# A change to a kernel

A Trainium2 kernel in raw Bass. Each change is traced through the code before it is run; then its result is given, and at the end why.

## The inputs

From the reference program:

~~~python
D_MODEL = 1024
BATCH = 1
SEQ = 512
DEPTH = 1
N_HEADS = 16
HEAD_DIM = 64
N_KV = 4
HPG = N_HEADS // N_KV
ATTN_DIM = N_HEADS * HEAD_DIM
KV_DIM = N_KV * HEAD_DIM
CMP_BLOCK = 32
CMP_STRIDE = 16
CMP_HIDDEN = 256
SEL_BLOCK = 64
N_SEL = 16
WINDOW = 512
Q_BLOCK = 128
FORCE_BONUS = 1e4
LRU_WIDTH = 1024
LRU_BLOCKS = 16
LRU_BW = LRU_WIDTH // LRU_BLOCKS
CONV_W = 4
LRU_C = 8.0
D_FF = -(-8 * D_MODEL // 768) * 256
IN_DIM = ATTN_DIM + 6 * KV_DIM + 3 * N_HEADS + 2 * LRU_WIDTH + 2 * D_MODEL
EPS = 1e-6
DEPTH_2 = 2
CHUNK = 64
QBLK = 128
POOL_WIDTH = D_MODEL
POOL_GROUPS = 4
POOL_GROUP = POOL_WIDTH // POOL_GROUPS
POOL_WINDOWS = (2, 4, 8, 16)
DIFF_QK_DIM = 128
DIFF_V_DIM = 2 * DIFF_QK_DIM
DIFF_HEADS = D_MODEL // DIFF_V_DIM
DIFF_QK_WIDTH = DIFF_HEADS * 2 * DIFF_QK_DIM
DIFF_V_WIDTH = DIFF_HEADS * DIFF_V_DIM
ROT_DIM = DIFF_QK_DIM // 4
ROPE_THETA = 500000.0
N_BRANCHES = 2
IN_WIDTH = POOL_WIDTH + 2 * DIFF_QK_WIDTH + DIFF_V_WIDTH + N_BRANCHES * D_MODEL
def setup_inputs(seed=0):
    out = dict(first_inputs(seed))
    for name, value in second_inputs(seed + 1).items():
        if name != "x":
            out[name + "_2"] = value
    return out
def setup_inputs(seed=0):
    import zlib
    import numpy as np
    out = dict(_drawn_inputs(seed))
    spreads = {}
    factors = {'norm1_g': 4.325,
     'q_norm_g': 8.0,
     'k_norm_g': 8.0,
     'cmp_pos_k': 8.0,
     'cmp_b1_k': 8.0,
     'cmp_b2_k': 21.795,
     'cmp_b1_v': 23.353,
     'cmp_b2_v': 8.0,
     'lru_ba': 8.0,
     'lru_bi': 8.0,
     'norm2_g': 3.099,
     'norm1_g_2': 2.991,
     'q_norm_g_2': 7.037,
     'k_norm_g_2': 6.734,
     'lam_k1_2': 3.096,
     'subln_g_2': 35.154,
     'pool_scale_2': 5.596,
     'norm2_g_2': 3.45}
    for name, (base, spread) in spreads.items():
        noise = np.random.default_rng([zlib.crc32(name.encode()), seed]).standard_normal(out[name].shape)
        drawn = base * np.exp(spread * noise) if base else spread * noise
        out[name] = __import__('jax').numpy.asarray(drawn.astype(out[name].dtype))
    for name, factor in factors.items():
        out[name] = (out[name] * factor).astype(out[name].dtype)
    return out
~~~

## The kernel

This version passes the check below. Parts that the changes do not touch are left out, as marked.

~~~python
from contextlib import ExitStack
import numpy as np
import concourse.bass as bass
from concourse import mybir
F32 = mybir.dt.float32
F32R = mybir.dt.float32r
ALU = mybir.AluOpType
ACT = mybir.ActivationFunctionType
AX = mybir.AxisListType
P = 128
T = 512
TT = T // P
D = 1024
KT = D // P
EPS = 1e-6
HEADS, HD, GROUPS = 16, 64, 4
NBLK, STRIDE, BLOCK = 31, 16, 32
HID = 256
DFF = 2816
FT = DFF // P
HEADS2, QK2, V2 = 4, 128, 256
LAYERS = 2
# ... lines 23 to 25 left out
C_KV, C_CMP, C_Q, C_LRU, C_MIX, C_WO, C_GU, C_DN, C_B2 = np.cumsum(
    [0, 12, 8, 8, 32, 16, 8, 44, 24]).tolist()
L_QKV, L_U, L_PW, L_GAB, L_WO, L_GU, L_DN, C_LAYER = np.cumsum(
    [0, 24, 8, 4, 16, 8, 44, 24]).tolist()
C_ALL = C_B2 + LAYERS * C_LAYER
T_IN, T_KV, T_CMP, T_Q, T_LRU, T_MIX, T_WO, T_GU, T_DN, T_B2 = np.cumsum(
    [0, 8, 12, 4, 8, 32, 16, 8, 44, 8]).tolist()
U_QKV, U_U, U_PW, U_GAB, U_WO, U_GU, U_DN, T_LAYER = np.cumsum(
    [0, 24, 8, 8, 16, 8, 44, 8]).tolist()
CONST = {}
# ... lines 36 to 82 left out
    at = CONST["edge"].start
# ... lines 84 to 93 left out
        self.sem, self.names = sem, {x: i for i, x in enumerate(names)}
    def at(self, n, name=None):
        return n * len(self.names) + (len(self.names) if name is None else self.names[name] + 1)
# ... lines 97 to 108 left out
def build(nc, a, out):
    with ExitStack() as ctx:
# ... lines 111 to 123 left out
        xT = keep(KT, T)
# ... lines 125 to 138 left out
        small = keep(64)
# ... lines 140 to 150 left out
        attnT = pl(2, KT, T, dt=F32R)
# ... lines 152 to 218 left out
        mix2 = pl(2, KT, T, dt=F32R)
# ... lines 220 to 227 left out
        yout = pl(TT, D)
        pl = Plan()
        hid = pl(2, FT, T, dt=F32R)
# ... lines 231 to 235 left out
        psA = pb("psA", 2, T)
        psS = pb("psS", 2, T)
        psT = pb("psT", 3, T)
        psO = pb("psO", T)
        ident, ones, blk = con[:, CONST["ident"]], con[:, CONST["ones"]], con[:, CONST["blk"]]
# ... lines 241 to 243 left out
        drained = steps("tile_drained", ["all"])
# ... lines 245 to 254 left out
        res_dve = steps("residual_vector", ["lo", "sum"])
# ... lines 256 to 310 left out
        mx_dve = steps("mix_vector", ["sum", "lo"])
        ff_act = steps("ffn_scalar", ["silu", "hi"])
        ff_dve = steps("ffn_vector", ["product", "lo"])
        ly_dve = steps("layer_vector", ["copy", "gains", "sub", "products", "diff", "lambda"])
        ly_pe = steps("layer_sums", ["sum"])
        ly_act = steps("layer_scalar", ["exp"])
# ... lines 317 to 333 left out
        m2_dve = steps("mix2_vector", ["pool", "attn", "sum", "lo"])
        ou_pe = steps("output_transposed", ["all"])
        ou_act = steps("output_copied", ["all"])
# ... lines 337 to 340 left out
        def settled(engine):
            engine.sem_inc(settles, 1)
# ... lines 343 to 353 left out
        def _(sp):
# ... lines 355 to 377 left out
            def rows(dst, r0, src, cols=slice(0, P)):
# ... lines 379 to 402 left out
            for dst, src in ((gwraw[:, :, :], w_in.rearrange("(k p) n -> p k n", p=P)[:, :, 2560:2608]),
# ... lines 404 to 408 left out
                sp.dma_start(dst, src).then_inc(g_in, 16)
                gd += 1
            assert gd == G_DMAS
            stage(C_KV + 4, 8, lambda i, s: halves(i * (2 * GROUPS * HD) + D + (2 + s // 2) * GROUPS * HD + s % 2 * HD, 2 * HD),
                  dst=to_half)
# ... lines 414 to 440 left out
            with sp.Fori(0, LAYERS) as l:
# ... lines 442 to 444 left out
                c0 = l * C_LAYER + C_B2
# ... lines 446 to 457 left out
        def _(pool):
            def split(c, rnd, s):
# ... lines 460 to 465 left out
                nc.gpsimd.tensor_tensor(w[:, 0], wraw[:, s], ones[:, 0:1].broadcast_to([P, KT * P]), ALU.mult).then_inc(wsplit.sem, 1)
                pool.wait_ge(wsplit.sem, wsplit.at(c, "hi"))
                nc.gpsimd.tensor_tensor(w[:, 1], wraw[:, s], hi_f(w[:, 0]), ALU.subtract).then_inc(wsplit.sem, 1)
# ... lines 469 to 474 left out
            def bias_of(n, hd, c=False):
                h = CONST["slope"].start + n + 8 * hd
                dst, name = (cbias, "cdist") if c else (bias, "dist")
                dist = con[:, CONST[name]]
                nc.gpsimd.tensor_tensor(dst[:, hd, :], dist, con[:, h:h + 1].broadcast_to(list(dist.shape)), ALU.mult).then_inc(b_pool.sem, 1)
            def query_lo(n):
                pool.wait_ge(b_pool.sem, b_pool.at(n, "head1" if n == 0 else "compressed1"))
                for hd in range(2):
                    rows = slice(hd * HD, (hd + 1) * HD)
                    pool.wait_ge(qi_act.sem, qi_act.at(n, f"head{hd}"))
                    nc.gpsimd.tensor_tensor(qz[rows, hd, 1, :], h_t[rows, :], hi_f(qz[rows, hd, 0, :]), ALU.subtract).then_inc(ql_pool.sem, 1)
# ... lines 486 to 505 left out
                    pool.wait_ge(um_dve.sem, um_dve.at(4 * n + 3, "max3"))
                    bias_of(n + 1, 1)
                if n < 5:
                    split_query(n + 3)
# ... lines 510 to 534 stand in the diff
                if kts[0] == 0:
                    if n < 2:
                        pe.wait_ge(drained.sem, drained.at(T_CMP + n))
                    else:
                        pe.wait_ge(cm_dve.sem, cm_dve.at(n - 2, "add"))
                    pe.wait_ge(wsplit.sem, wsplit.at(C_Q + n))
                for kt in kts:
                    i = three(psA[:, n % 2, :], lambda h: wsp[:, n % 2, h, kt, :], lambda h: xg[:, h, kt, :], kt == 0, kt == KT - 1, True)
                if kts[-1] == KT - 1:
                    i.then_inc(used.sem, 1)
            def query_sums(n):
                pe.wait_ge(qs_act.sem, qs_act.at(n))
                mm(psA[:, n % 2, :], blk, h_sq[:, :], start=True, stop=True).then_inc(q_pe.sem, 1)
# ... lines 548 to 595 left out
            def c_values(n, hd):
                pe.wait_ge(cl_dve.sem, cl_dve.at(n))
                three(psO[:, :], lambda h: vc[:, h, n // 4, :], lambda h: PTc[h][:, :], False, True, True).then_inc(cv_pe.sem, 1)
# ... lines 599 to 622 left out
            for n in range(8):
                U, last, ahead = 4 * n, n == 7, n < 6
                unit(U, *[(query, n + 2, range(4))] * ahead)
                unit(U + 1, (c_transposes, n), *[(query, n + 2, range(4, 8))] * ahead)
                c_values(n, 0)
                unit(U + 2, *[(c_scores, n + 1)] * (not last))
                unit(U + 3, *[(query_sums, n + 2)] * ahead)
                c_values(n, 1)
# ... lines 631 to 640 stand in the diff
                i.then_inc(used.sem, 1)
            def free(t):
# ... lines 643 to 651 stand in the diff
                return i
            def norm(k, n):
                pe.wait_ge(res_dve.sem, res_dve.at(n))
                mm(psO[:, :], ones, acc[:, :], start=True, stop=True).then_inc(nm_pe.sem, 1)
            def headnorm(n, sums, w=T):
                pe.wait_ge(hn_act.sem, hn_act.at(n, "square"))
                mm(psO[:, 0:w], sums, h_sq[:, 0:w], start=True, stop=True).then_inc(hn_pe.sem, 1)
            def headnorm2(n, x):
# ... lines 660 to 662 left out
                mm(psO[:, :], ones, sq[:, x % 2, :], start=True, stop=True).then_inc(h2_pe.sem, 1)
# ... lines 664 to 685 left out
            def products2(n):
                pe.wait_ge(a2_dve.sem, a2_dve.at(n, "lo"))
                for d in range(2):
                    for kt in range(TT):
                        w = T - kt * P
                        i = three(psS[:, d, kt * P:T], lambda h: vtok2[:, h, kt, d * P:(d + 1) * P],
                                  lambda h: PT2[:, h, PT_AT[kt]:PT_AT[kt] + w], kt == 0, kt == TT - 1, True)
                i.then_inc(a2_pe.sem, 1)
            def sums2(n):
                pe.wait_ge(a2_act.sem, a2_act.at(n, "square1"))
                mm(psT[:, 2, :], ones, Pm2[:, 1, 0:T], start=True, stop=False)
                mm(psT[:, 2, :], ones, Pm2[:, 1, T:2 * T], start=False, stop=True).then_inc(a2_pe.sem, 1)
            pe.wait_ge(c_in, 16)
            pe.wait_ge(g1_in, 16)
            nc.tensor.transpose(psT[:, 0, 0:KT], prow0[0:KT, :], con[0:KT, 0:KT]).then_inc(su_pe.sem, 1)
            for f in range(KT):
                if f % 4 == 0:
                    pe.wait_ge(x_in[f // 4], 16)
                if f >= 2:
                    free(f)
# ... lines 706 to 714 stand in the diff
            nc.tensor.transpose(psS[:, 1, 0:PAR_N], prow[0:PAR_N, :], con[0:PAR_N, 0:PAR_N]).then_inc(su_pe.sem, 1)
            nc.tensor.transpose(psS[:, 1, 256:256 + 2 * PAR2_N], prow2[0:2 * PAR2_N, :],
                                con[0:2 * PAR2_N, 0:2 * PAR2_N]).then_inc(su_pe.sem, 1)
            pe.wait_ge(cg_dve.sem, cg_dve.at(0, "gw_lo"))
            for kt in range(KT):
                i = three(psS[0:48, 0, :], lambda h: gw[:, h, kt, :], lambda h: xg[:, h, kt, :], kt == 0, kt == KT - 1)
            i.then_inc(cg_pe.sem, 1)
            def v_transposes(n):
                src = kvraw[:, (6, 7, 10, 11)[n], :]
                for t in range(TT):
                    i = nc.tensor.transpose(psT[:, n % 3, t * P:(t + 1) * P], src[:, t * P:(t + 1) * P], ident)
                i.then_inc(vt_pe.sem, 1)
            pe.wait_ge(drained.sem, drained.at(T_KV + 11))
# ... lines 728 to 738 left out
            for kv, bank in enumerate((psA, psS)):
                for s in range(4):
# ... lines 741 to 743 left out
                    chunk(C_CMP + 4 * kv + s, s, bank[:, m, 0:160].rearrange("p (g n) -> p g n", n=32),
                          lambda h, kt: E[:, kv, h, :, half * KT + kt:half * KT + kt + 249:8],
                          first=half == 0, last=half == 1)
# ... lines 747 to 754 left out
            def compressed():
                pe.wait_ge(drained.sem, drained.at(T_CMP + 3))
# ... lines 757 to 767 left out
            attention_pe(pe, free, three, compressed, compressed_norm)
            pe.wait_ge(lw_dve.sem, lw_dve.at(0))
            with pe.Fori(0, KT) as m:
                c, t = C_LRU + m * 4, T_LRU + m * 4
                for s in range(3):
                    proj(c + s, t + s, s)
                pe.wait_ge(lr_dve.sem, lr_dve.at(m, "w1"))
                for w in range(2):
                    three(psS[:, w, :], lambda h: bd[:, h, w, :], lambda h: xcr[:, h, :], True, True).then_inc(lr_pe.sem, 1)
                proj(c + 3, t + 3, 3, lambda h, kt: attnT[:, h, kt, :])
            with pe.Fori(0, KT // 2) as i:
                for s in range(4):
                    src = lruT if s % 2 else xg
# ... lines 781 to 797 stand in the diff
                values2(n0, 1)
                with pe.Fori(0, HEADS2 - 1) as h:
                    n = l * HEADS2 + h
                    c, t = c0 + h * 6 + 6, t0 + h * 6 + 6
                    proj(c, t, 0)
                    scores2(n)
                    proj(c + 1, t + 1, 1)
                    headnorm2(n + 1, 0)
                    proj(c + 2, t + 2, 2)
                    transposes2(n)
                    headnorm2(n + 1, 1)
                    proj(c + 3, t + 3, 3)
# ... lines 810 to 824 left out
                proj(c + 3, t + 3, 3)
                sums2(n)
                for m in range(4, KT):
                    proj(c + m, t + m, m)
                pe.wait_ge(up_dve.sem, up_dve.at(l))
                for g in range(4):
                    c, t = c0 + (L_PW + g), t0 + (U_PW + 2 * g)
                    pe.wait_ge(wsplit.sem, wsplit.at(c))
                    for m in range(2):
                        free(t + m)
                        for k in range(2):
                            i = three(psA[:, m, :], lambda x: wsp[:, g % SPLIT, x, 2 * k + m, :],
                                      lambda x: mix2[:, x, 2 * g + k, :], k == 0, k == 1)
                    i.then_inc(used.sem, 1)
# ... lines 839 to 852 stand in the diff
            v = nc.vector
            count = [0]
            def link(i):
                i.then_inc(su_dve.sem, 1)
                count[0] += 1
                dve.wait_ge(su_dve.sem, count[0])
            def drain(c, t, s, dst):
                dve.wait_ge(used.sem, used.at(c))
                v.scalar_tensor_tensor(dst, psA[:, s % 2, :], -0.5, c_rs[:, :], ALU.mult, ALU.mult).then_inc(drained.sem, 1)
            def flat(b):
                return b[:, :, :, :].rearrange("p h k t -> p h (k t)")
            def residual(n, m, s, gain, add, c=None):
                x = xT[:, :, :].rearrange("p k t -> p (k t)")[:, bass.ds(m * T, T)]
                g2 = flat(xg)
                if add:
                    dve.wait_ge(used.sem, used.at(c))
                    v.tensor_tensor(x, x, psA[:, s, :], ALU.add).then_inc(drained.sem, 1)
                dve.wait_ge(res_act.sem, res_act.at(n, "hi"))
                v.scalar_tensor_tensor(g2[:, 1, bass.ds(m * T, T)], x, gain, hi_f(g2[:, 0, bass.ds(m * T, T)]),
                                       ALU.mult, ALU.subtract).then_inc(res_dve.sem, 1)
                if not add and n:
                    dve.wait_ge(res_dve.sem, res_dve.at(n - 1))
                dve.wait_ge(res_act.sem, res_act.at(n, "square"))
                v.tensor_tensor(acc[:, :], acc[:, :], sq[:, s, :], ALU.add).then_inc(res_dve.sem, 1)
            def norm(k):
                dve.wait_ge(nm_act.sem, nm_act.at(k))
                v.scalar_tensor_tensor(n_b[:, :], psO[:, :], D * EPS, n_r2[:, :], ALU.add, ALU.mult).then_inc(nm_dve.sem, 1)
                dve.wait_ge(nm_dve.sem, nm_dve.at(k, "newton"))
                v.scalar_tensor_tensor(c_rs[:, :], n_b[:, :], 3.0, n_r0[:, :], ALU.subtract, ALU.mult).then_inc(nm_dve.sem, 1)
                v.memset(acc[:, :], 0.0).then_inc(nm_dve.sem, 1)
                dve.wait_ge(nm_dve.sem, nm_dve.at(k))
                settled(dve)
            def headnorm(n, src, gain, dst_lo, dst_hi, dim, w=T):
                dve.wait_ge(hn_act.sem, hn_act.at(n, "root2"))
                v.scalar_tensor_tensor(n_b[:, 0:w], psO[:, 0:w], dim * EPS, n_r2[:, 0:w], ALU.add, ALU.mult).then_inc(hn_dve.sem, 1)
                dve.wait_ge(hn_dve.sem, hn_dve.at(n, "newton"))
                v.scalar_tensor_tensor(n_b[:, 0:w], n_b[:, 0:w], 3.0, n_r0[:, 0:w], ALU.subtract, ALU.mult).then_inc(hn_dve.sem, 1)
                dve.wait_ge(hn_dve.sem, hn_dve.at(n, "scale"))
                v.scalar_tensor_tensor(h_t[:, 0:w], src, gain, n_b[:, 0:w], ALU.mult, ALU.mult).then_inc(hn_dve.sem, 1)
                dve.wait_ge(hn_act.sem, hn_act.at(n, "hi"))
                v.tensor_tensor(dst_lo, h_t[:, 0:w], hi_f(dst_hi), ALU.subtract).then_inc(hn_dve.sem, 1)
            def pcol(name, i=0):
                return par[:, PAR[name].start + i:PAR[name].start + i + 1]
            def setup_copy(f):
                dve.wait_ge(su_pe.sem, 2 + f)
                v.tensor_copy(xT[:, f, :], psA[:, f % 2, :]).then_inc(drained.sem, 1)
            v.memset(small[:, 60:61], EPS).then_inc(eps_in.sem, 1)
# ... lines 900 to 917 left out
            v.tensor_tensor(gw[:, 1], gwraw[:, :, :], hi_f(gw[:, 0]), ALU.subtract).then_inc(cg_dve.sem, 1)
            for kv in range(2):
                dve.wait_ge(su_dve.sem, count[0])
                v.tensor_tensor(w2[:, kv, 1], w2raw[:, kv], hi_f(w2[:, kv, 0]), ALU.subtract).then_inc(cg_dve.sem, 1)
            def blocks(n):
                kv, x = n // 2, n % 2
                dve.wait_ge(e_act.sem, e_act.at(n, "hi"))
                v.tensor_tensor(Et[:, 1], kvraw[:, n, :], hi_f(Et[:, 0]), ALU.subtract).then_inc(e_dve.sem, 1)
# ... lines 926 to 929 left out
            for n in range(12):
                drain(C_KV + n, T_KV + n, n, kvraw[:, n, :])
# ... lines 932 to 942 left out
            v.scalar_tensor_tensor(gsc[0:48, :], psS[0:48, 0, :], -0.5, c_rs[0:48, :], ALU.mult, ALU.mult).then_inc(cg_dve.sem, 1)
# ... lines 944 to 946 left out
            def value_lo(n):
                br, x = n // 2, n % 2
                dve.wait_ge(vt_act.sem, vt_act.at(n))
                v.tensor_tensor(vtok[:, br, 1, :, x * P:(x + 1) * P], psT[:, n % 3, :].rearrange("p (k d) -> p k d", d=P),
                                hi_f(vtok[:, br, 0, :, x * P:(x + 1) * P]), ALU.subtract).then_inc(vt_dve.sem, 1)
# ... lines 952 to 1034 left out
            def out_lo(n, hd):
                rows = slice(hd * HD, (hd + 1) * HD)
# ... lines 1037 to 1064 left out
            for b in range(2):
# ... lines 1066 to 1069 left out
                src = (vcraw, vcraw2)[b][32 * b:32 * b + 32, b::2, :]
# ... lines 1071 to 1079 left out
            for n in range(8):
                U, last = 4 * n, n == 7
# ... lines 1082 to 1120 left out
            with dve.Fori(0, KT) as m:
# ... lines 1122 to 1129 left out
                dve.wait_ge(drained.sem, drained.at(t))
# ... lines 1131 to 1138 left out
                for b in range(2):
                    rows = slice(b * HD, (b + 1) * HD)
# ... lines 1141 to 1152 left out
                v.tensor_tensor(mixT[:, :, :].rearrange("p k t -> p (k t)")[:, bass.ds(m * T, T)], mg[:, :], psA[:, 1, :],
                                ALU.mult).then_inc(drained.sem, 1)
# ... lines 1155 to 1166 left out
            with dve.Fori(0, KT) as m:
# ... lines 1168 to 1172 left out
                v.tensor_tensor(gl[:, :], mg[:, :], psA[:, 1, :], ALU.mult).then_inc(drained.sem, 1)
                dve.wait_ge(drained.sem, drained.at(t + 1))
                v.tensor_tensor(xc[:, :], gl[:, :], mixf[:, at], ALU.add).then_inc(mx_dve.sem, 1)
                dve.wait_ge(mx_act.sem, mx_act.at(m, "hi"))
                v.tensor_tensor(mrgf[:, 1, at], xc[:, :], hi_f(mrgf[:, 0, at]), ALU.subtract).then_inc(mx_dve.sem, 1)
            def tail_dve(c0, t0, k, n, ff, gain2, gain1):
                with dve.Fori(0, 4) as i:
                    for s in range(2):
                        residual(i * 2 + (n + s), i * 2 + s, s, gain2(i * 2 + s), True, c0 + i * 2 + s)
                norm(k)
                hf = flat(hid)
                with dve.Fori(0, FT) as f:
                    c, t = c0 + 8 + f * 2, t0 + 8 + f * 2
                    drain(c, t, 0, fg[:, 0, :])
                    drain(c + 1, t + 1, 1, fu[:, :])
                    dve.wait_ge(drained.sem, drained.at(t + 1))
                    dve.wait_ge(ff_act.sem, ff_act.at(f + ff, "silu"))
                    v.tensor_tensor(ft[:, :], fg[:, 1, :], fu[:, :], ALU.mult).then_inc(ff_dve.sem, 1)
                    dve.wait_ge(ff_act.sem, ff_act.at(f + ff, "hi"))
                    at = bass.ds(f * T, T)
                    v.tensor_tensor(hf[:, 1, at], ft[:, :], hi_f(hf[:, 0, at]), ALU.subtract).then_inc(ff_dve.sem, 1)
                c1, t1 = c0 + 8 + 2 * FT, t0 + 8 + 2 * FT
# ... lines 1195 to 1201 stand in the diff
            def layer_col(name, m=0):
                return lay[:, PAR2[name].start + m:PAR2[name].start + m + 1]
            r32 = slice(0, 32)
            def rotated2(n, x):
                c = n * 4 + x
# ... lines 1207 to 1210 left out
                settled(dve)
# ... lines 1212 to 1215 left out
            def headnorm2(n, x):
                c = n * 4 + x
                dve.wait_ge(h2_root.sem, h2_root.at(c, "root2"))
                v.scalar_tensor_tensor(n_b[:, :], psO[:, :], QK2 * EPS, n_r2[:, :], ALU.add, ALU.mult).then_inc(h2_dve.sem, 1)
                dve.wait_ge(h2_dve.sem, h2_dve.at(c, "newton"))
                v.scalar_tensor_tensor(n_b[:, :], n_b[:, :], 3.0, n_r0[:, :], ALU.subtract, ALU.mult).then_inc(h2_dve.sem, 1)
# ... lines 1222 to 1224 left out
            def low2(n, x):
                dve.wait_ge(h2_hi.sem, h2_hi.at(n * 4 + x, "hi"))
                v.tensor_tensor(qk2[:, x, 1], norm2[:, :], hi_f(qk2[:, x, 0]), ALU.subtract).then_inc(h2_lo.sem, 1)
            def values2(n, x):
                dve.wait_ge(v2_act.sem, v2_act.at(n * 2 + x))
                at = slice(x * P, (x + 1) * P)
                v.tensor_tensor(vtok2[:, 1, :, at], psT[:, x, :].rearrange("p (k d) -> p k d", d=P), hi_f(vtok2[:, 0, :, at]),
                                ALU.subtract).then_inc(v2_dve.sem, 1)
# ... lines 1233 to 1243 left out
                        step(v.tensor_tensor_reduce(out=Pm2[:, c, P_AT[qt]:P_AT[qt] + w], in0=con2[:, CON2["chunk"]][:, T - w:T],
                                                    in1=psS[:, x % 2, 0:w], scale=1.0, scalar=-3.3e38, op0=ALU.add, op1=ALU.max,
                                                    accum_out=st2[:, o + qt:o + qt + 1]))
# ... lines 1247 to 1261 left out
            def lo2(n):
                dve.wait_ge(a2_act.sem, a2_act.at(n, "hi"))
                v.tensor_tensor(PT2[:, 1, :], psT[:, :, :].rearrange("p b t -> p (b t)")[:, 0:1280], hi_f(PT2[:, 0, :]),
                                ALU.subtract).then_inc(a2_dve.sem, 1)
            def out2(n, h):
                dve.wait_ge(a2_act.sem, a2_act.at(n, "root2"))
                v.scalar_tensor_tensor(n_b[:, :], psT[:, 2, :], V2 * EPS, n_r2[:, :], ALU.add, ALU.mult).then_inc(a2_dve.sem, 1)
                dve.wait_ge(a2_dve.sem, a2_dve.at(n, "newton"))
                v.scalar_tensor_tensor(n_b[:, :], n_b[:, :], 3.0, n_r0[:, :], ALU.subtract, ALU.mult).then_inc(a2_dve.sem, 1)
# ... lines 1271 to 1273 left out
                    v.scalar_tensor_tensor(af[:, bass.ds(h * 2 * T + d * T, T)] if not isinstance(h, int) else aT2[:, 2 * h + d, :], os2[:, d, :], layer_col("sub", d), n_b[:, :],
                                           ALU.mult, ALU.mult).then_inc(a2_dve.sem, 1)
            dve.wait_ge(c2_in, 16)
            with dve.Fori(0, LAYERS) as l:
                c0, t0 = l * C_LAYER + C_B2, l * T_LAYER + T_B2
                def once(i, name):
                    i.then_inc(ly_dve.sem, 1)
                    dve.wait_ge(ly_dve.sem, ly_dve.at(l, name))
                once(v.tensor_copy(lay[:, :], par2[:, bass.ds(l * PAR2_N, PAR2_N + KT)]), "copy")
                once(v.tensor_scalar(lay[:, PAR2["qg"].start:PAR2["kg"].stop], lay[:, PAR2["qg"].start:PAR2["kg"].stop], -0.5, None, ALU.mult), "gains")
                init = con[:, bass.ds(l * 2 + CONST["lam"].start, 1)]
# ... lines 1285 to 1294 stand in the diff
                        dve.wait_ge(drained.sem, drained.at(t + x))
                def raw_values(c, t, x):
                    tile2(c, t, 4 + x)
                    v.sem_inc(v2_raw.sem, 1)
                n0 = l * HEADS2
                tile2(c0, t0, 0)
                rotated2(n0, 0)
                tile2(c0, t0, 1)
                rotated2(n0, 1)
                for x in range(4):
                    headnorm2(n0, x)
                    if x < 2:
                        tile2(c0, t0, x + 2)
                    else:
                        raw_values(c0, t0, x - 2)
# ... lines 1310 to 1315 stand in the diff
                with dve.Fori(0, HEADS2 - 1) as h:
                    n = l * HEADS2 + h
                    c, t = c0 + h * 6 + 6, t0 + h * 6 + 6
                    tile2(c, t, 0)
                    softmax2(n)
# ... lines 1321 to 1343 left out
                def pool2(m):
# ... lines 1345 to 1348 left out
                    dve.wait_ge(drained.sem, drained.at(t))
                    src = ur[:, m % 2]
                    for k in range(g + 1):
                        dst, b = (ya, yb)[k % 2], 1 << k
# ... lines 1353 to 1355 left out
                        src = dst
# ... lines 1357 to 1373 left out
                for m in range(KT):
                    dve.wait_ge(used.sem, used.at(c0 + (L_PW + m // 2)))
                    v.tensor_scalar(poolT[:, m, :], psA[:, m % 2, :], layer_col("ps", m), None, ALU.mult).then_inc(drained.sem, 1)
                dve.wait_ge(drained.sem, drained.at(t0 + (U_PW + 7)))
                settled(dve)
                pf, af = (x[:, :, :].rearrange("p k t -> p (k t)") for x in (poolT, aT2))
                with dve.Fori(0, KT) as m:
                    n = l * KT + m
                    at = bass.ds(m * T, T)
                    for s in range(2):
                        drain(c0 + L_GAB + m * 2 + s, t0 + U_GAB + m * 2 + s, s, mg2[:, s, :])
                    for s, (name, src) in enumerate((("ga", pf), ("gb", af))):
                        dve.wait_ge(m2_act.sem, m2_act.at(n, name))
                        v.tensor_tensor(mg2[:, s, :], mg2[:, s, :], src[:, at], ALU.mult).then_inc(m2_dve.sem, 1)
                    dve.wait_ge(m2_dve.sem, m2_dve.at(n, "attn"))
                    v.tensor_tensor(mt2[:, :], mg2[:, 0, :], mg2[:, 1, :], ALU.add).then_inc(m2_dve.sem, 1)
                    dve.wait_ge(m2_act.sem, m2_act.at(n, "hi"))
                    v.tensor_tensor(flat(mix2)[:, 1, at], mt2[:, :], hi_f(flat(mix2)[:, 0, at]), ALU.subtract).then_inc(m2_dve.sem, 1)
# ... lines 1392 to 1396 left out
        def _(act):
# ... lines 1398 to 1404 left out
            def roots(sums, dim, of, n, w=T):
                ac(n_r2[:, 0:w], sums, ACT.Ln, bias=small[:, 60:61], scale=1.0 / dim).then_inc(of.sem, 1)
                act.wait_ge(of.sem, of.at(n, "log"))
                ac(n_r0[:, 0:w], n_r2[:, 0:w], ACT.Exp, scale=-0.5).then_inc(of.sem, 1)
                act.wait_ge(of.sem, of.at(n, "root"))
                ac(n_r2[:, 0:w], n_r0[:, 0:w], ACT.Square, scale=dim ** -0.5).then_inc(of.sem, 1)
            def residual(n, t, m, s, gain):
                x = xT[:, :, :].rearrange("p k t -> p (k t)")[:, bass.ds(m * T, T)]
                act.wait_ge(drained.sem, drained.at(t))
                ac(flat(xg)[:, 0, bass.ds(m * T, T)], x, ACT.Copy, scale=gain).then_inc(res_act.sem, 1)
                ac(sq[:, s, :], x, ACT.Square).then_inc(res_act.sem, 1)
            def norm(k):
                logexp()
                act.wait_ge(nm_pe.sem, nm_pe.at(k))
                roots(psO[:, :], D, nm_act, k)
# ... lines 1420 to 1473 left out
            def query_hi(n):
                act.wait_ge(q_dve.sem, q_dve.at(n, "apply"))
                for hd in range(2):
                    rows = slice(hd * HD, (hd + 1) * HD)
# ... lines 1478 to 1485 left out
            def hi(U):
# ... lines 1487 to 1489 left out
                ac(PT[:, 0, :], psT[:, :, :].rearrange("p b t -> p (b t)")[:, 0:1280], ACT.Copy).then_inc(uh_act.sem, 1)
            def c_exps(n):
                act.wait_ge(cm_dve.sem, cm_dve.at(n))
                pcf = Pc[:, :, :, :].rearrange("p q h n -> p (q h n)")
                ac(pcf, pcf, ACT.Exp, scale=HD ** -0.5).then_inc(ce_act.sem, 1)
            def c_hi(n):
                act.wait_ge(ct_pe.sem, ct_pe.at(n))
                ac(PTc[0][0:HD, :], psA[0:HD, (n + 1) % 2, :], ACT.Copy).then_inc(ch_act2.sem, 1)
            def out_hi(n, hd):
                rows = slice(hd * HD, (hd + 1) * HD)
                act.wait_ge(cv_pe.sem, cv_pe.at(2 * n + hd))
                ac(attnT[rows, 0, n, :], psO[rows, :], ACT.Copy).then_inc(oh_act.sem, 1)
# ... lines 1502 to 1511 left out
            for n in range(8):
                U, last = 4 * n, n == 7
# ... lines 1514 to 1541 left out
            ac(z, z, ACT.Exp, scale=-1.0).then_inc(sp_act.sem, 1)
# ... lines 1543 to 1548 left out
            with act.Fori(0, KT) as m:
# ... lines 1550 to 1561 left out
                act.wait_ge(drained.sem, drained.at(T_LRU + m * 4 + 1))
                step(ac(gl[:, :], gl[:, :], ACT.Gelu_apprx_tanh))
                act.wait_ge(drained.sem, drained.at(T_LRU + m * 4 + 2))
# ... lines 1565 to 1575 left out
            with act.Fori(0, KT) as m:
                act.wait_ge(drained.sem, drained.at(T_MIX + m * 2))
                ac(mg[:, :], mg[:, :], ACT.Sigmoid).then_inc(mx_act.sem, 1)
                act.wait_ge(mx_dve.sem, mx_dve.at(m, "sum"))
                ac(flat(attnT)[:, 0, bass.ds(m * T, T)], xc[:, :], ACT.Copy).then_inc(mx_act.sem, 1)
            act.dma_start(con2[:, :], a["const"][:, CONST_2:CONST_N]).then_inc(c2_in, 16)
            def tail_act(t0, k, n, ff, gain2, gain1):
                with act.Fori(0, 4) as i:
                    for s in range(2):
                        residual(i * 2 + (n + s), t0 + i * 2 + s, i * 2 + s, s, gain2(i * 2 + s))
                norm(k)
                nc.scalar.preload_act_table_set("silu_and_others")
                with act.Fori(0, FT) as f:
                    act.wait_ge(drained.sem, drained.at(t0 + 8 + f * 2))
                    ac(fg[:, 1, :], fg[:, 0, :], ACT.Silu).then_inc(ff_act.sem, 1)
                    act.wait_ge(ff_dve.sem, ff_dve.at(f + ff, "product"))
                    ac(flat(hid)[:, 0, bass.ds(f * T, T)], ft[:, :], ACT.Copy).then_inc(ff_act.sem, 1)
                t1 = t0 + 8 + 2 * FT
# ... lines 1594 to 1600 stand in the diff
                if x >= 2:
                    act.wait_ge(h2_pe.sem, h2_pe.at(n * 4 + (x - 2)))
                ac(sq[:, x % 2, :], raw2[:, x, :], ACT.Square).then_inc(h2_act.sem, 1)
                act.wait_ge(h2_act.sem, h2_act.at(n * 4 + x, "square"))
                gain = PAR2["kg" if x >= 2 else "qg"]
                ac(raw2[:, x, :], raw2[:, x, :], ACT.Copy, scale=lay[:, gain]).then_inc(h2_act.sem, 1)
            def roots2(n, x):
                c = n * 4 + x
                act.wait_ge(h2_pe.sem, h2_pe.at(c))
                roots(psO[:, :], QK2, h2_root, c)
            def hi2(n, x):
                c = n * 4 + x
                act.wait_ge(h2_dve.sem, h2_dve.at(c, "apply"))
                ac(qk2[:, x, 0], norm2[:, :], ACT.Copy).then_inc(h2_hi.sem, 1)
            def values2(n, x):
                act.wait_ge(v2_pe.sem, v2_pe.at(n * 2 + x))
                ac(vtok2[:, 0, :, x * P:(x + 1) * P], psT[:, x, :].rearrange("p (k d) -> p k d", d=P), ACT.Copy).then_inc(v2_act.sem, 1)
            def exps2(n):
                for c in range(2):
                    o = 32 * c
                    act.wait_ge(a2_dve.sem, a2_dve.at(n, f"max{c}"))
                    for qt in range(TT):
                        pq = Pm2[:, c, P_AT[qt]:P_AT[qt] + P * (qt + 1)]
                        ac(pq, pq, ACT.Exp, bias=st2[:, o + 4 + qt:o + 5 + qt], scale=QK2 ** -0.5,
                           accum_out=st2[:, o + 8 + qt:o + 9 + qt]).then_inc(a2_act.sem, 1)
            def split2(n):
                act.wait_ge(a2_pe.sem, a2_pe.at(n, "t"))
                ac(PT2[:, 0, :], psT[:, :, :].rearrange("p b t -> p (b t)")[:, 0:1280], ACT.Copy).then_inc(a2_act.sem, 1)
            def outsquares2(n):
                act.wait_ge(a2_pe.sem, a2_pe.at(n, "v"))
                for d in range(2):
                    ac(os2[:, d, :], psS[:, d, :], ACT.Copy).then_inc(a2_act.sem, 1)
                    ac(Pm2[:, 1, d * T:(d + 1) * T], psS[:, d, :], ACT.Square).then_inc(a2_act.sem, 1)
            def outroots2(n):
                act.wait_ge(a2_pe.sem, a2_pe.at(n, "sums"))
# ... lines 1636 to 1645 stand in the diff
                    roots2(n0, x)
                    hi2(n0, x)
                values2(n0, 0)
                values2(n0, 1)
                with act.Fori(0, HEADS2 - 1) as h:
                    n = l * HEADS2 + h
                    t = t0 + h * 6 + 6
                    square2(t, n + 1, 0)
                    exps2(n)
                    roots2(n + 1, 0)
                    square2(t, n + 1, 1)
# ... lines 1657 to 1670 left out
                def pooled2(m):
                    act.wait_ge(up_dve.sem, up_dve.at(l, f"mean{m}"))
                    ac(mix2[:, 0, m], pr[:, :], ACT.Copy).then_inc(up_act.sem, 1)
# ... lines 1674 to 1684 left out
                with act.Fori(0, KT) as m:
                    n = l * KT + m
                    for s in range(2):
                        act.wait_ge(drained.sem, drained.at(t0 + U_GAB + m * 2 + s))
                        ac(mg2[:, s, :], mg2[:, s, :], ACT.Sigmoid).then_inc(m2_act.sem, 1)
                    act.wait_ge(m2_dve.sem, m2_dve.at(n, "sum"))
                    ac(flat(mix2)[:, 0, bass.ds(m * T, T)], mt2[:, :], ACT.Copy).then_inc(m2_act.sem, 1)
                tail_act(t0 + U_WO, l * 2 + 3, l * 16 + 24, l * FT + FT, lambda m: lay[:, bass.ds(m + PAR2["n2"].start, 1)],
# ... lines 1693 to 1699 stand in the diff
def kernel(**inputs):
    import concourse.bacc as bacc
    from concourse.bass_utils import run_bass_kernel_spmd
    nc = bacc.Bacc("TRN2", target_bir_lowering=False, num_devices=1)
    arrays = {name: np.ascontiguousarray(value) for name, value in inputs.items()}
# ... lines 1705 to 1710 left out
~~~

## The check

Each version is built for the chip and then run in the instruction-level simulator with its race detector on. The run must end, and the outputs must be finite and agree with the reference within bounds. A version can fail by a data race, a semaphore race, a deadlock, NaN or inf, wrong values, a read of memory that it has not written, or a refusal by the build. The simulator fills memory that was never written with NaN and refuses most reads of bytes that still belong to an earlier tile.

## Change 1, to the kernel above

~~~diff
--- before.py
+++ after.py
@@ -510,25 +510,25 @@
             with pool.Fori(C_LRU // RAW, C_ALL // RAW) as i:
                 for s in range(RAW):
                     split(i * RAW + s, i, s)
-        def tail_pe(pe, chunk, free, proj, norm, c0, t0, src, k, n, ff):
+        def tail_pe(pe, chunk, free, proj, norm, split_by, c0, t0, src, ready, k, n, ff):
             with pe.Fori(0, 4) as i:
                 for s in range(2):
-                    proj(c0 + i * 2 + s, t0 + i * 2 + s, s, lambda h, kt: src[:, h, kt, :])
+                    proj(c0 + i * 2 + s, t0 + i * 2 + s, s, lambda h, kt: src[:, h, kt, :], None if s else ready)
+            proj(c0 + 8, t0 + 8, 0, ready=split_by(res_dve, n))
             norm(k, n + 7)
-            with pe.Fori(0, FT) as i:
+            proj(c0 + 9, t0 + 9, 1)
+            with pe.Fori(1, FT) as i:
                 for s in range(2):
                     proj(c0 + 8 + i * 2 + s, t0 + 8 + i * 2 + s, s)
-            pe.wait_ge(ff_dve.sem, ff_dve.at(ff + FT - 1))
-            settled(pe)
             c1, t1 = c0 + 8 + 2 * FT, t0 + 8 + 2 * FT
             with pe.Fori(0, 4) as i:
                 for m in range(2):
                     free(t1 + i * 2 + m)
                     for q in range(3):
                         s = 3 * m + q
-                        chunk(c1 + i * 6 + s, s, psA[:, m, :], lambda h, kt: hid[:, h, q * KT + kt, :],
-                              min(KT, FT - q * KT), q == 0, q == 2)
-            norm(k + 1, n + 15)
+                        rows = min(KT, FT - q * KT)
+                        pe.wait_ge(ff_dve.sem, ff_dve.at(ff + q * KT + rows - 1))
+                        chunk(c1 + i * 6 + s, s, psA[:, m, :], lambda h, kt: hid[:, h, q * KT + kt, :], rows, q == 0, q == 2)
         def attention_pe(pe, free, three, compressed, compressed_norm):
             mm = nc.tensor.matmul
             def query(n, kts):
@@ -631,10 +631,12 @@
         @block.tensor
         def _(pe):
             mm = nc.tensor.matmul
-            def chunk(c, s, dst, rhs, kts=KT, first=True, last=True):
+            def chunk(c, s, dst, rhs, kts=KT, first=True, last=True, ready=None):
                 pe.wait_ge(wsplit.sem, wsplit.at(c))
                 w = wsp[:, s % SPLIT]
                 for kt in range(kts):
+                    if ready is not None:
+                        ready(kt)
                     for n, (wh, xh) in enumerate(((0, 0), (0, 1), (1, 0))):
                         i = mm(dst, w[:, wh, kt, :], rhs(xh, kt), start=first and kt == 0 and n == 0,
                                stop=last and kt == kts - 1 and n == 2)
@@ -643,9 +645,14 @@
                 pe.wait_ge(drained.sem, drained.at(t - 2))
             def rhs_x(h, kt):
                 return xg[:, h, kt, :]
-            def proj(c, t, s, rhs=rhs_x):
+            def proj(c, t, s, rhs=rhs_x, ready=None):
                 free(t)
-                chunk(c, s, psA[:, s % 2, :], rhs)
+                chunk(c, s, psA[:, s % 2, :], rhs, ready=ready)
+            def split_by(of, n):
+                def ready(kt):
+                    if kt in (0, KT - 1):
+                        pe.wait_ge(of.sem, of.at(n + max(kt, KT - 2)))
+                return ready
             def three(dst, lh, rh, start=False, stop=False, skip=False):
                 for n, (x, y) in enumerate(((0, 0), (0, 1), (1, 0))):
                     i = mm(dst, lh(x), rh(y), start=start and n == 0, stop=stop and n == 2, skip_group_check=skip)
@@ -706,9 +713,11 @@
                 for t in range(TT):
                     i = nc.tensor.transpose(psA[:, f % 2, t * P:(t + 1) * P], xin[:, t, f * P:(f + 1) * P], ident)
                 i.then_inc(su_pe.sem, 1)
-            norm(0, 7)
-            pe.wait_ge(res_dve.sem, res_dve.at(7))
-            with pe.Fori(0, 3) as i:
+            for s in range(4):
+                proj(C_KV + s, T_KV + s, s, ready=None if s else lambda kt: pe.wait_ge(res_dve.sem, res_dve.at(kt)))
+                if s == 0:
+                    norm(0, 7)
+            with pe.Fori(1, 3) as i:
                 for s in range(4):
                     proj(C_KV + i * 4 + s, T_KV + i * 4 + s, s)
             pe.wait_ge(p_in, P_DMAS * 16 + 16)
@@ -781,17 +790,16 @@
                     if s == 1:
                         pe.wait_ge(lr_dve.sem, lr_dve.at(7))
                     proj(C_MIX + i * 4 + s, T_MIX + i * 4 + s, s, lambda h, kt: src[:, h, kt, :])
-            pe.wait_ge(mx_dve.sem, mx_dve.at(7))
-            tail_pe(pe, chunk, free, proj, norm, C_WO, T_WO, attnT, 1, 8, 0)
+            tail_pe(pe, chunk, free, proj, norm, split_by, C_WO, T_WO, attnT, split_by(mx_dve, 0), 1, 8, 0)
             with pe.Fori(0, LAYERS) as l:
                 c0, t0 = l * C_LAYER + C_B2, l * T_LAYER + T_B2
-                pe.wait_ge(ly_dve.sem, ly_dve.at(l, "products"))
-                mm(psO[:, 0:2], ones, small[:, 32:34], start=True, stop=True).then_inc(ly_pe.sem, 1)
-                pe.wait_ge(ly_dve.sem, ly_dve.at(l))
-                settled(pe)
                 n0 = l * HEADS2
                 for x in range(6):
-                    proj(c0 + x, t0 + x, x)
+                    proj(c0 + x, t0 + x, x, ready=None if x else split_by(res_dve, l * 16 + 16))
+                    if x == 0:
+                        norm(l * 2 + 2, l * 16 + 23)
+                        pe.wait_ge(ly_dve.sem, ly_dve.at(l, "products"))
+                        mm(psT[:, 2, 0:2], ones, small[:, 32:34], start=True, stop=True).then_inc(ly_pe.sem, 1)
                     if 1 <= x <= 4:
                         headnorm2(n0, x - 1)
                 values2(n0, 0)
@@ -839,14 +847,13 @@
                 with pe.Fori(0, KT) as m:
                     for s in range(2):
                         proj(c0 + L_GAB + m * 2 + s, t0 + U_GAB + m * 2 + s, s)
-                pe.wait_ge(m2_dve.sem, m2_dve.at(l * KT + 7))
-                settled(pe)
-                tail_pe(pe, chunk, free, proj, norm, c0 + L_WO, t0 + U_WO, mix2, l * 2 + 3, l * 16 + 24, l * FT + FT)
+                tail_pe(pe, chunk, free, proj, norm, split_by, c0 + L_WO, t0 + U_WO, mix2, split_by(m2_dve, l * KT), l * 2 + 3, l * 16 + 24, l * FT + FT)
+            pe.wait_ge(drained.sem, drained.at(T_B2 + LAYERS * T_LAYER - 1))
             for t in range(TT):
-                if t:
-                    pe.wait_ge(ou_act.sem, ou_act.at(t - 1))
+                if t >= 2:
+                    pe.wait_ge(ou_act.sem, ou_act.at(t - 2))
                 for f in range(KT):
-                    i = nc.tensor.transpose(psT[:, f // 4, f % 4 * P:(f % 4 + 1) * P], xT[:, f, t * P:(t + 1) * P], ident)
+                    i = nc.tensor.transpose((psT, psS)[t % 2][:, f // 4, f % 4 * P:(f % 4 + 1) * P], xT[:, f, t * P:(t + 1) * P], ident)
                 i.then_inc(ou_pe.sem, 1)
         @block.vector
         def _(dve):
@@ -1195,7 +1202,6 @@
                 with dve.Fori(0, 4) as i:
                     for s in range(2):
                         residual(i * 2 + (n + 8 + s), i * 2 + s, s, gain1(i * 2 + s), True, c1 + i * 6 + (3 * s + 2))
-                norm(k + 1)
             def col2(i):
                 return par2[:, bass.ds(i, 1)]
             tail_dve(C_WO, T_WO, 1, 8, 0, lambda m: col("n2", m), lambda m: col2(m + PAR2["n1"].start))
@@ -1285,10 +1291,7 @@
                 once(v.tensor_scalar(lay[:, PAR2["sub"]], lay[:, PAR2["sub"]], con[:, bass.ds(l * 2 + (CONST["lam"].start + 1), 1)], None, ALU.mult), "sub")
                 lq = lay[:, PAR2["lam"]].rearrange("p (c x) -> p c x", x=2)
                 once(v.tensor_tensor(small[:, 32:34].unsqueeze(2), lq[:, :, 0:1], lq[:, :, 1:2], ALU.mult), "products")
-                dve.wait_ge(ly_act.sem, ly_act.at(l))
-                once(v.tensor_tensor(small[:, 36:37], small[:, 35:36], small[:, 34:35], ALU.subtract), "diff")
-                once(v.tensor_tensor(small[:, 36:37], small[:, 36:37], init, ALU.subtract), "lambda")
-                settled(dve)
+                norm(l * 2 + 2)
                 def tile2(c, t, x):
                     drain(c + x, t + x, x, raw2[:, x, :])
                     if x >= 4:
@@ -1310,6 +1313,9 @@
                     low2(n0, x)
                     if x < 2:
                         rotated2(n0, x + 2)
+                dve.wait_ge(ly_act.sem, ly_act.at(l))
+                once(v.tensor_tensor(small[:, 36:37], small[:, 35:36], small[:, 34:35], ALU.subtract), "diff")
+                once(v.tensor_tensor(small[:, 36:37], small[:, 36:37], init, ALU.subtract), "lambda")
                 values2(n0, 0)
                 values2(n0, 1)
                 settled(dve)
@@ -1594,7 +1600,6 @@
                 with act.Fori(0, 4) as i:
                     for s in range(2):
                         residual(i * 2 + (n + 8 + s), t1 + i * 2 + s, i * 2 + s, s, gain1(i * 2 + s))
-                norm(k + 1)
             tail_act(T_WO, 1, 8, 0, lambda m: col("n2", m), lambda m: par2[:, bass.ds(m + PAR2["n1"].start, 1)])
             def square2(t, n, x):
                 act.wait_ge(drained.sem, drained.at(t + x))
@@ -1636,10 +1641,11 @@
                 roots(psT[:, 2, :], V2, a2_act, n)
             with act.Fori(0, LAYERS) as l:
                 t0 = l * T_LAYER + T_B2
+                n0 = l * HEADS2
+                norm(l * 2 + 2)
+                square2(t0, n0, 0)
                 act.wait_ge(ly_pe.sem, ly_pe.at(l))
-                ac(small[:, 34:36], psO[:, 0:2], ACT.Exp).then_inc(ly_act.sem, 1)
-                n0 = l * HEADS2
-                square2(t0, n0, 0)
+                ac(small[:, 34:36], psT[:, 2, 0:2], ACT.Exp).then_inc(ly_act.sem, 1)
                 for x in range(4):
                     if x < 3:
                         square2(t0, n0, x + 1)
@@ -1693,7 +1699,7 @@
                          lambda m: lay[:, bass.ds(m + PAR2_N, 1)])
             for t in range(TT):
                 act.wait_ge(ou_pe.sem, ou_pe.at(t))
-                ac(yout[:, t, :], psT[:, 0:2, :].rearrange("p b d -> p (b d)"), ACT.Copy).then_inc(ou_act.sem, 1)
+                ac(yout[:, t, :], (psT, psS)[t % 2][:, 0:2, :].rearrange("p b d -> p (b d)"), ACT.Copy).then_inc(ou_act.sem, 1)
                 act.wait_ge(ou_act.sem, ou_act.at(t))
                 act.dma_start(out[0, t * P:(t + 1) * P, :], yout[:, t, :]).then_inc(stored, 16)
             act.wait_ge(stored, TT * 16)
~~~

### Trace

1. Hunks in order.
 - tail_pe: new arguments `split_by` and `ready`. The first gate projection moves before `norm(k)`, the loop becomes `Fori(1, FT)`, the `ff_dve` wait is split per q, and `norm(k + 1)` and a `settled(pe)` go. Touches psA, psO, xg, hid.
 - chunk/proj: an optional `ready(kt)` wait; `split_by` is defined.
 - Setup: KV projection 0 waits per kt and runs before `norm(0, 7)`; then `Fori(1, 3)`.
 - PE layer: `norm(l*2+2)` comes after projection 0; the lambda sums go to psT bank 2 instead of psO; the `ly_dve.at(l)` wait and settled are dropped.
 - PE end: a `drained` wait; output transposes alternate psT and psS.
 - DVE: the tail norm is dropped, a norm enters the layer, and diff/lambda move later.
 - ACT: the tail norm is dropped, a norm starts the layer, the exp moves after `square2(t0, n0, 0)`, and the output copy alternates banks.

2. Counts of `split_by`. `at(n)` with two names is 2n+2. For `res_dve`, n=8: kt 0 waits at(14)=30, kt 7 waits at(15)=32. DVE raises "lo" then "sum" per index, so 30 means slices 0..6 have lo, and each lo waited for `res_act` "hi". Slice 7 is read only after 32. For `mx_dve`, n=0: 14 and 16, with "lo" the last name. For `m2_dve`, l*KT+6 and +7, again with "lo" last. ACT or DVE writing slice 7 while PE reads 0..6 touches disjoint columns. In the attnT/mix2 loop only s=0 waits; s=1 follows on the same queue. These close.

3. Setup. `ready` waits at(kt)=2kt+2 per slice. `free(8)` waits drained.at(6)=7, so `setup_copy(6)` has left psA bank 0 while copy 7 may still read bank 1: different banks. Trip s=1 waits drained 8; s=2 waits `drained.at(8)`, the first KV drain. Can that cycle? DVE drains after norm(0), which needs nm_act, then nm_pe, issued after s=0. PE runs s=0, norm, s=1, s=2, so no cycle. Then i=1 gives C_KV+4..7 and i=2 gives 8..11: twelve chunks in order, same slots s. The pool's split conditions are partly left out; the printed part asks nothing of norm.

4. FFN order. `proj(c0+8, t0+8, 0)` frees on drained t0+6, the residual add of m=6 from psA bank 0. Then norm; then c0+9 into bank 1, freed by t0+7; then i=1 starts at c0+10, waiting drained t0+8, raised after DVE's norm. DVE's norm needs nm_pe, which PE reaches after c0+8. No cycle. Slots 0 and 1 as before, and chunk order equals pool order. Could hid overwrite attnT while it is still read? ACT writes hid after Silu, after drain of c0+8, after used of c0+8, after all source matmuls. That closes it.

5. Down projection. The waits are ff+7, ff+15, and q=2 with rows 6: ff+21. The slices read are 0..7, 8..15 and 16..21, and "lo" follows ACT's "hi". `free(t1)` waits for the gate drain of f=21 and `free(t1+1)` for the up drain. Can the next residual overwrite xg too early? It waits used of its down chunk, after every FFN matmul. This closes.

6. Norm numbering. Old k+1: 2, then 4, 6. New layer norms: l=0 gives 2, l=1 gives 4; tails use 1, 3, 5. Norm 6 vanishes on PE, DVE and ACT alike, and no printed line waits for it. Residual range: tail n=8 plus 8 gives 16..23, and layer 0 uses `split_by(res_dve, 16)` and norm at 23. Layer 1: 32..39. Correct. acc is cleared in each retained norm before its next accumulation.

7. Layer start across three engines. DVE: copy, gains, sub, products, norm, tile 0. PE: projection 0, norm, wait products, psT sum. ACT: norm, square2 (waits drained t0), ly_pe, exp. Each wait points to an earlier item, and DVE's `ly_act` wait comes only after four headnorms, which do not need lambda. ACT between needs ly_pe only, and PE has raised it before x=1. No cycle.
 Is lay read by square2 before "gains"? It waits drained t0, issued after gains was completed by `once`.

8. psO. `headnorm2(n0, 0)` writes psO after x=1. Does DVE's norm still read it? The deciding wait in that helper is left out, but the matmul needs sq, which ACT squares only after drained t0, after DVE's norm wait on nm_dve. With the wait needed for sq, psO is safe, and the removed `ly_dve.at(l)` wait had guarded only the exp read that has left psO.

9. psT bank 2. Earlier readers: attention copies or the previous layer's `psT[:, 2, :]` roots and newton, all finished before the m2 or mx values PE waited for in the tail. Next writers: values2 uses banks 0 and 1; transposes2 fills 1280 columns, half of bank 2. Its wait is left out, but its operand follows softmax on DVE, and DVE waited `ly_act` before softmax. ACT's exp read is thereby ordered. Operand legality: ScalarE may read PSUM, the matmul output is two fp32 columns, start and stop both set.

10. lay overwrite. The copy of layer 1 now follows the residual loop directly, without a norm between. ACT's gain reads: DVE waited `res_act` "square" of the last index, after "hi". DVE's own gain read in "lo" precedes by one instruction (the acc sum) on the same queue. Is that unordered? It is write-after-read; the Trainium skill describes the VectorE queue as strict FIFO and the next op as held until the pipe empties. Its warning concerns reads of a just-written value, which this is not. It closes on the skill, with slight doubt about the detector.

11. Lambda. small[:, 36] is written through `once` before values2 and softmax2. The printed lines show no other reader. Exp and Ln tables: ACT's `norm` calls logexp just before, and Copy and Square follow. Fine.

12. Output. U_DN=108, T_LAYER=116, so the last add is T_B2+2*116-1, which is the wait. t=0 uses psT banks 0,1; t=1 psS; t=2 waits ou_act 0; t=3 waits ou_act 1. ACT reads one pair while PE writes the other. psS was last read by outsquares2, long before. yout is written after ou_pe, after every hid read.

13. Dropped settled calls. The printed body is only `sem_inc(settles, 1)`, and the rest near it is left out. Every place where it went no longer has a wait standing right before a loop: projections or norm stand there, and DVE's norm keeps its own. No printed wait reads `settles`.

14. Weighing. No certain fault is found. The riskiest new access is the sum in psT bank 2, closed by DVE's `dve.wait_ge(ly_act.sem, ly_act.at(l))` before softmax; the lay write-after-read is the remaining small doubt. The forecast is a pass.

Verdict before the run: it passes the check (chance of passing: 86 in 100).

### Result

The version failed with a data race.

~~~text
RaceCondition: Single-core race (core 0)
WRITE(b8_56) without proper synchronization with prior op READ(b8_56) which is DVE instruction #1648, but this WRITE is only synchronized with DVE instructions through #1647.
Prior Instruction I-10200 : DVE TensorScalarPtr out=[dt.float32r@b4_52_set:R[DVE_tmp_10198][[8192, 128], [1, 512]]] in=[dt.float32@b1_49_set:R[DVE_tmp_10183][[4096, 128], [1, 512]], dt.float32@b8_56_set:R[DVE_tmp_10205][[40, 128], [1, 1]], dt.float32@b4_52_set:R[DVE_tmp_10207][[8192, 128], [1, 512]]] op0=AluOpType.mult reverse0=False op1=AluOpType.subtract reverse1=False apply_transpose=False is_tensor_scalar_addr=False is_scalar_tensor_tensor=True is_tensor_tensor_scan=False negate_second_output=False  update:S[residual_vector]++1
Current Instruction I-8921 : DVE TensorCopy out=[dt.float32@b8_56_set:[[40, 128], [1, 40]]] in=[dt.float32@b7_55_set:R[DVE_tmp_8926][[96, 128], [1, 40]]]  update:S[layer_vector]++1
~~~

## Trying a fix

Step 10 found it: the "lo" instruction I-10200 (#1648) reads its gain from b8_56, `lay`, and copy I-8921 overwrites it, synchronized only through #1647. Queue order did not close this; the copy must wait for `res_dve` through index l*16+23.

~~~diff
--- before.py
+++ after.py
@@ -1286,4 +1286,5 @@
                     i.then_inc(ly_dve.sem, 1)
                     dve.wait_ge(ly_dve.sem, ly_dve.at(l, name))
+                dve.wait_ge(res_dve.sem, res_dve.at(l * 16 + 23))
                 once(v.tensor_copy(lay[:, :], par2[:, bass.ds(l * PAR2_N, PAR2_N + KT)]), "copy")
                 once(v.tensor_scalar(lay[:, PAR2["qg"].start:PAR2["kg"].stop], lay[:, PAR2["qg"].start:PAR2["kg"].stop], -0.5, None, ALU.mult), "gains")
~~~

The wait asks for 48 on layer 0 and 80 on layer 1, the totals after residuals 23 and 39. Both have been issued by DVE before the copy and need nothing later, so no cycle arises, and every gain read is completed first. ScalarE's gain reads are covered by the last "square" wait. The remaining risk is a second race that this one hid, in psT bank 2 or in a left-out helper. Chance of passing: 85 in 100.

The patched version passed the check.

The run confirms that one `res_dve` wait before the copy clears the race and that nothing hidden behind it shows; the patched version was not run on a chip. The wait holds the copy until the last gain read has completed, which removes the reported race. `res_dve.at(l * 16 + 23)` also counts the final "sum", one instruction past the last gain read. A wait for `res_dve.at(n + 15)` after the second residual loop of `tail_dve` would serve too. The moved norms and alternating output banks stay.

## Why change 1 failed

The race detector's rule, from the message: a DVE write after a DVE read of the same bytes needs a wait or an explicit drain that shows the read complete. Before, the tail's `norm(k + 1)` waited on `nm_act`, behind PE's `res_dve.at(n)`.

On a chip the harm is unclear: the Trainium skill's PSUM page calls the queue FIFO and its VectorE page measures same-engine read-after-write hazards, but one instruction lies between here, and this write-after-read is not measured.

The trace in hindsight. Step 10 found the very pair and closed it wrongly: "the Trainium skill describes the VectorE queue as strict FIFO and the next op as held until the pipe empties". It took issue order as enough for the checker, though it noted "slight doubt about the detector". The last DVE waits before the copy are `res_act` waits, which prove ACT's reads done, not DVE's last one. The VectorE page also says a next op that is not held starts earlier than the drain, which step 10 left out.

Step 13 was incomplete: that DVE's norm keeps its own settled call is true of the norms that stay, but at the tail's end the norm was gone, with its settled call and its waits. Step 6 checked the dropped norm's numbering and the clearing of `acc`, but did not list the waits that left with it. Step 14 then ranked the psT sum as the riskiest access and the `lay` pair as a small doubt, which was the wrong order.

To carry over. When a block that holds waits is moved or removed, list the completion waits it held, and check each buffer that is rewritten after its old place, in the next trip too, against the last accesses before it, those of the same engine included; here DVE queue order alone did not satisfy the race detector.
